# A change to a kernel

A Trainium2 kernel in Tile. Each change is traced through the code before it is run; then its result is given, and at the end why.

## The inputs

From the reference program:

~~~python
D_MODEL = 1024
BATCH = 1
SEQ = 1024
DEPTH = 1
MIX_WIDTH = D_MODEL
CONV_CH = MIX_WIDTH // 2
RWKV_CH = MIX_WIDTH - CONV_CH
RWKV_HEAD = 64
RWKV_HEADS = RWKV_CH // RWKV_HEAD
CONV_WIDTH = 31
LORA_W = 64
LORA_A = 64
LORA_G = 128
RWKV_PROJ = 3 * RWKV_CH + LORA_W + LORA_A + LORA_G
IN_PROJ = 2 * CONV_CH + RWKV_PROJ
RWKV_SPLITS = [RWKV_CH, 2 * RWKV_CH, 3 * RWKV_CH, 3 * RWKV_CH + LORA_W, 3 * RWKV_CH + LORA_W + LORA_A]
PEER_HEADS = 8
PEER_NKEYS = 128
PEER_EXPERTS = PEER_NKEYS * PEER_NKEYS
PEER_DQ = 256
PEER_TOPK = 16
PEER_CHUNK = 128
RMS_EPS = 1e-6
LN_EPS = 1e-5
GN_EPS = 64e-5
kernel_name = 'hymba_conv_rwkv7_peer_adaln_block'
F32 = jnp.float32
_drawn_inputs = setup_inputs
def setup_inputs(seed: int = 0) -> dict:
    key = jax.random.key(seed)
    ks = iter(jax.random.split(key, 32))
    def nrm(shape, scale):
        return scale * jax.random.normal(next(ks), shape, jnp.float32)
    def gain(shape):
        return 1.0 + nrm(shape, 0.02)
    L = DEPTH
    return {
        'x': nrm((BATCH, SEQ, D_MODEL), 1.0),
        'c': nrm((BATCH, D_MODEL), 1.0),
        'ada_w': nrm((L, D_MODEL, 6 * D_MODEL), D_MODEL ** -0.5),
        'ada_b': nrm((L, 6 * D_MODEL), 0.02),
        'norm_mix_g': gain((L, D_MODEL)),
        'w_in': nrm((L, D_MODEL, IN_PROJ), D_MODEL ** -0.5),
        'conv_dw_w': nrm((L, CONV_WIDTH, CONV_CH), CONV_WIDTH ** -0.5),
        'conv_dw_b': nrm((L, CONV_CH), 0.02),
        'conv_ln_w': gain((L, CONV_CH)),
        'conv_ln_b': nrm((L, CONV_CH), 0.02),
        'rwkv_mu': jax.random.uniform(next(ks), (L, RWKV_PROJ), jnp.float32),
        'rwkv_w0': jax.random.uniform(next(ks), (L, RWKV_CH), jnp.float32, -6.0, 1.0),
        'rwkv_w2': nrm((L, LORA_W, RWKV_CH), 0.5 * LORA_W ** -0.5),
        'rwkv_a0': nrm((L, RWKV_CH), 0.1),
        'rwkv_a2': nrm((L, LORA_A, RWKV_CH), 0.5 * LORA_A ** -0.5),
        'rwkv_g2': nrm((L, LORA_G, RWKV_CH), LORA_G ** -0.5),
        'rwkv_k_k': 0.85 + nrm((L, RWKV_CH), 0.02),
        'rwkv_k_a': gain((L, RWKV_CH)),
        'rwkv_r_k': nrm((L, RWKV_HEADS, RWKV_HEAD), 0.1),
        'rwkv_gn_w': gain((L, RWKV_CH)),
        'rwkv_gn_b': nrm((L, RWKV_CH), 0.02),
        'w_out': nrm((L, MIX_WIDTH, D_MODEL), MIX_WIDTH ** -0.5),
        'norm_ffn_g': gain((L, D_MODEL)),
        'peer_w_q': nrm((L, D_MODEL, PEER_HEADS * PEER_DQ), D_MODEL ** -0.5),
        'peer_sub_keys': nrm((L, PEER_HEADS, 2, PEER_NKEYS, PEER_DQ // 2), (PEER_DQ // 2) ** -0.5),
        'peer_u': nrm((L, PEER_EXPERTS, D_MODEL), D_MODEL ** -0.5),
        'peer_v': nrm((L, PEER_EXPERTS, D_MODEL), (PEER_HEADS * PEER_TOPK) ** -0.5),
        'final_g': gain((D_MODEL,)),
    }
def setup_inputs(seed=0):
    import zlib
    import numpy as np
    out = dict(_drawn_inputs(seed))
    spreads = {}
    factors = {'ada_b': 3.018,
     'norm_mix_g': 5.505,
     'conv_dw_b': 64.0,
     'conv_ln_w': 64.0,
     'conv_ln_b': 64.0,
     'rwkv_w2': 18.248,
     'rwkv_a0': 5.381,
     'rwkv_k_k': 24.2,
     'rwkv_k_a': 3.486,
     'rwkv_gn_w': 64.0,
     'rwkv_gn_b': 64.0,
     'norm_ffn_g': 64.0,
     'final_g': 9.455,
     'peer_w_q': 3.251,
     'peer_sub_keys': 3.223,
     'peer_u': 3.934,
     'peer_v': 3.241}
    for name, (base, spread) in spreads.items():
        noise = np.random.default_rng([zlib.crc32(name.encode()), seed]).standard_normal(out[name].shape)
        drawn = base * np.exp(spread * noise) if base else spread * noise
        out[name] = __import__('jax').numpy.asarray(drawn.astype(out[name].dtype))
    for name, factor in factors.items():
        out[name] = (out[name] * factor).astype(out[name].dtype)
    return out
~~~

## The kernel

This version passes the check below. Parts that the changes do not touch are left out, as marked.

~~~python
import math
from contextlib import ExitStack
import concourse.bass as bass
import concourse.tile as tile
from concourse import mybir
from concourse.masks import make_identity
from concourse._compat import with_exitstack
F32 = mybir.dt.float32
F32R = mybir.dt.float32r
I32 = mybir.dt.int32
U32 = mybir.dt.uint32
AF = mybir.ActivationFunctionType
# ... lines 13 to 20 left out
C = 64
NH = 8
TOPK = 16
def _groups():
    out, ends, n = [], [], 0
    for lo, hi in ((0, TOPK // 2), (TOPK // 2, TOPK)):
        for a in range(hi):
            b0, b1 = lo // (a + 1), hi // (a + 1)
            if b0 == b1:
                continue
# ... lines 31 to 47 left out
               ("dw_w", 4 * TAPS), ("ada_b", 48)):
    COLS[_n] = (_o, _w)
    _o += _w
NCOL = _o
MACROS = [128, 128, 256, 256, 256]
GATHER = (0, 2, 6, 7)
GE = 4
RUN_EXPERTS = True
# ... lines 56 to 66 stand in the diff
    __slots__ = ("eng", "fn", "a", "k", "outs", "ins", "dur", "lag", "dma")
    def __init__(self, eng, fn, a, k, outs, ins, dur, lag, dma=0.0):
        self.eng, self.fn, self.a, self.k, self.outs, self.ins = eng, fn, a, k, outs, ins
        self.dur, self.lag, self.dma = dur, lag, dma
class Wait:
    __slots__ = ("cond",)
    def __init__(self, cond):
        self.cond = cond
# ... lines 75 to 81 left out
class Eng:
    def __init__(self, name, eng):
        self._n, self._e = name, eng
    def __getattr__(self, m):
        fn = getattr(self._e, m)
        n = self._n
        def make(*a, **k):
            aps = [x for x in a if _isap(x)] + [x for x in k.values() if _isap(x)]
            out = k.get("out", a[0] if a else None)
            outs = [out.name]
            if n == "PE":
                mov = a[2] if len(a) > 2 else k["in_"]
                cols = _free(mov)
                st = a[1]
                cols = max(cols, _free(st))
                if m == "transpose" or (int(st.shape[0]) <= 64 and _free(st) <= 64):
                    dur = cols * 0.85
                elif mov.dtype == F32:
                    dur = cols * 1.68
                else:
                    dur = max(cols * 0.422, 107)
# ... lines 103 to 122 left out
                if "accum_out" in k or m == "tensor_tensor_reduce":
# ... lines 124 to 137 left out
class Issue:
# ... lines 139 to 145 left out
        self.over = set()
        self.by = {}
        self.bias = {}
        self.ahead = {}
# ... lines 150 to 152 left out
    def tile(self, pool, shape, dt, name, tag, bufs):
        t = pool.tile(shape, dt, name=name, tag=tag, bufs=bufs)
        ring = self.rings.setdefault((id(pool), tag), [])
        if len(ring) >= bufs:
            old = ring.pop(0)
            self.wr[t.name] = self.ac.get(old, 0.0)
            self.by[t.name] = None
        ring.append(t.name)
        return t
# ... lines 162 to 178 left out
        if op.dma and self.cur in self.lead and self.lead[self.cur]():
# ... lines 180 to 190 left out
    def transfer(self, ready, dur):
# ... lines 192 to 195 left out
        for i in range(len(busy)):
            s = max(ready, busy[i][1])
            if i + 1 == len(busy) or s + dur <= busy[i + 1][0]:
                break
# ... lines 200 to 204 left out
    def go(self, streams, until=None):
        until = until or (lambda: all(u in self.over for u in streams))
        heads = self.heads
        while not until():
            best, moved = None, False
            for st in streams:
                if st in self.over:
                    continue
                h = heads.get(st)
                while h is None or (isinstance(h, Wait) and h.cond()):
                    h = next(st, self)
                    moved = True
                    if h is self:
                        self.over.add(st)
                        break
                heads[st] = h
                if h is self or isinstance(h, Wait):
                    continue
                s = self.start(h) + self.bias.get((st, h.eng), 0.0)
                if best is None or s < best[0] - 1e-9:
                    best = (s, st)
            if best is None and moved:
                continue
            if best is None:
                assert until(), "streams wait for each other: " + " ".join(u.__name__ for u in streams if u not in self.over)
                break
            st = self.cur = best[1]
# ... lines 232 to 238 stand in the diff
    V, A, PE, G = Eng("DVE", nc.vector), Eng("ACT", nc.scalar), Eng("PE", nc.tensor), Eng("POOL", nc.gpsimd)
    def LD(out, in_):
        nb = _free(out) * 4 * int(out.shape[0])
        return Op("SP", nc.sync.dma_start, (out, in_), {}, [out.name], [in_.name, out.name], 60, 0, dma=nb / 360.0)
# ... lines 243 to 249 stand in the diff
    psumD = ctx.enter_context(tc.tile_pool(name="psumD", bufs=1, space=PSUM))
    psumC = ctx.enter_context(tc.tile_pool(name="psumC", bufs=1, space=PSUM))
    sel = ctx.enter_context(tc.tile_pool(name="sel", bufs=1))
    first = ExitStack()
    const1 = first.enter_context(tc.tile_pool(name="const1", bufs=1))
    act = first.enter_context(tc.tile_pool(name="act", bufs=1))
    rw = first.enter_context(tc.tile_pool(name="rw", bufs=1))
    gts = first.enter_context(tc.tile_pool(name="gts", bufs=1))
    psum = first.enter_context(tc.tile_pool(name="psum", bufs=1, space=PSUM))
    def tl(pool, shape, name, tag=None, bufs=1, dt=F32):
        return iss.tile(pool, shape, dt, name, tag or name, bufs)
    def pA():
        return tl(psum, [128, 512], "pA", bufs=PSA)
    def pB(shape=(128, 4, 128)):
        return tl(psum, list(shape), "pB", bufs=3)
    def pC():
        return tl(psumC, [128, 512], "pC", bufs=1)
# ... lines 267 to 270 left out
    def dump(name, ap):
        if dbg is not None and name in dbg:
            nc.sync.dma_start(dbg[name], ap)
    NT = sum(MACROS) // 128
    GT_ = [i for i in range(NT) if i in GATHER]
    DT_ = [i for i in range(NT) if i not in GATHER]
    ND = len(DT_)
    NTD = 128 * ND
    WB = 4
    SB = 2
    XB = 3
    CB = {}
    done = DoneDict(xblk=0, taps=0, s=0, sused=0, xs=0, yin=0, ymt=0, conv=0, B=0, ym=0, sel=0, ada=0, fetch=0, used=0, lock=0, G=0)
    def soonest(*ways):
        return min(ways, key=lambda w: iss.free.get(w[-2]._n, 0.0) + w[-1])[0]
# ... lines 286 to 293 left out
    ident = const.tile([128, 128], F32, name="ident")
# ... lines 295 to 304 left out
    vec.tensor_scalar(oneh64, oneh, 1.0 / 64, None, op0=ALU.mult)
    def select(out, src, pattern, base, cm, op, fill=0.0):
        gps.affine_select(out=out, in_=src, pattern=pattern, base=base, channel_multiplier=cm,
# ... lines 308 to 310 left out
    scr = iss.tile(gat, [128, 128], F32, "scr", "row", ROWS)
    scr2 = iss.tile(gat, [128, 128], F32, "scr2", "row", ROWS)
# ... lines 313 to 325 left out
    for half in range(2):
        hs = slice(64 * half, 64 * half + 64)
        select(scr2[:, 0:C], scr[:, 0:C], [[1, C]], 64 * half, -1, ALU.is_gt)
        vec.tensor_copy(gmask[hs, 0, :], scr2[hs, 0:C])
        select(scr2[:, C:2 * C], scr[:, C:2 * C], [[1, C]], 64 * half, -1, ALU.is_ge)
        vec.tensor_copy(gmask[hs, 1, :], scr2[hs, C:2 * C])
    idc = const1.tile([128, C], F32, name="idc")
    vec.tensor_copy(idc[0:64], ident[0:64, 0:64])
# ... lines 334 to 343 stand in the diff
    for k in range(NLEV):
        vec.tensor_scalar(m1, pidx, k, None, op0=ALU.arith_shift_right)
        vec.tensor_scalar(m2, sidx, k, 1, op0=ALU.arith_shift_right, op1=ALU.bitwise_or)
        vec.tensor_tensor(lmask[:, k, :], m1, m2, op=ALU.is_equal)
        vec.tensor_scalar(m2, sidx, k, None, op0=ALU.arith_shift_right)
        vec.tensor_tensor(m1, m1, m2, op=ALU.not_equal)
        vec.tensor_tensor(lmask[:, k, :], lmask[:, k, :], m1, op=ALU.mult)
# ... lines 351 to 356 left out
    for i, e in enumerate((RMS_EPS, LN_EPS, GN_EPS)):
# ... lines 358 to 360 left out
    vec.tensor_scalar(onemu, cv("mu"), -1.0, 1.0, op0=ALU.mult, op1=ALU.add)
    oneka = const1.tile([128, 4], F32, name="oneka")
    vec.tensor_scalar(oneka, cv("k_a"), -1.0, 1.0, op0=ALU.mult, op1=ALU.add)
# ... lines 364 to 368 left out
    sc_bc = iss.tile(gat, [128, 8, 128], F32, "sc_bc", "u2", 1)
# ... lines 370 to 372 left out
    a_ffn = const.tile([128, 8], F32, name="a_ffn")
    SH1, SC1, GT1, SH2, SC2, GT2 = (modc[:, 8 * i:8 * i + 8] for i in range(6))
# ... lines 375 to 380 left out
    def weights(src, wtag):
        wt = []
# ... lines 383 to 386 left out
    def ada_dve(ns, wtag, ps_of, rowpool):
        for n in ns:
            row = tl(*rowpool)
            for k in range(KB):
                wt = tl(act if wtag == "A" else sel, [128, 512], "wt" + wtag, bufs=WB)
# ... lines 392 to 400 left out
    def ada_chunks(ns, wtag, ps_of, rowpool):
        for n in ns:
            ps = ps_of()
            for k in range(KB):
                wt = tl(act if wtag == "A" else sel, [128, 512], "wt" + wtag, bufs=WB)
                yield LD(wt, ada_w[n, :, k])
                yield PE.matmul(ps, sc_bc[:, k, :], wt, start=k == 0, stop=k == KB - 1)
            row = tl(*rowpool)
# ... lines 409 to 415 left out
        yield A.activation(out, x, AF.Abs_reciprocal_sqrt, bias=epsc[eps] if eps else 0.0)
        yield V.scalar_tensor_tensor(t, x, eps, out, op0=ALU.add, op1=ALU.mult)
        yield V.scalar_tensor_tensor(t, t, -0.5, out, op0=ALU.mult, op1=ALU.mult)
        yield V.scalar_tensor_tensor(out, t, 1.5, out, op0=ALU.add, op1=ALU.mult)
    def mods(x, acol, shcol, n, pool, tag, ps):
        yield from norm(x, n, pool, tag, ps)
        yield from affine(x, acol, shcol)
    def norm(x, n, pool, tag, ps, wide=None):
        if wide is not None:
            yield A.activation(wide, x, AF.Square)
        for k in range(KB):
            if wide is None:
                sq = tl(pool, [128, n], "sq" + tag)
                yield A.activation(sq, x[:, k, :], AF.Square)
            yield PE.matmul(ps[:, :n], onesD, sq if wide is None else wide[:, k, :], start=k == 0, stop=k == KB - 1)
        rs = tl(sel, [128, n], "rsC", tag="qT") if tag == "C" else tl(pool, [128, n], "rs" + tag)
        sq = tl(pool, [128, n], "sq" + tag)
        yield from rsqrt(rs, sq, ps[:, :n], RMS_EPS)
        kn = 1024 // n
        for k in range(0, KB, kn):
            yield V.tensor_tensor(x[:, k:k + kn, :], x[:, k:k + kn, :],
                                  rs.unsqueeze(1).to_broadcast([128, kn, n]), op=ALU.mult)
    def affine(x, acol, shcol):
        for k in range(KB):
            if shcol is not None:
                yield A.activation(x[:, k, :], x[:, k, :], AF.Identity, scale=acol[:, k:k + 1],
                                   bias=shcol[:, k:k + 1])
            else:
                yield A.activation(x[:, k, :], x[:, k, :], AF.Copy, scale=acol[:, k:k + 1])
    xT_v = xT.rearrange("(k p) t -> p k t", p=128)
    outT_v = outT.rearrange("(k p) t -> p k t", p=128)
    XS, YM, YIN, SC, SEL = {}, {}, {}, {}, {}
    def stream_a():
        u = tl(act, [128, 8, 256], "uA")[:, :, :MACROS[0]]
        yield LD(u, xT_v[:, :, 0:MACROS[0]])
        wide = tl(act, [128, 8, 128], "sqw", tag="xs", bufs=XB) if MACROS[0] == 128 else None
# ... lines 452 to 457 left out
        t0 = 0
# ... lines 459 to 461 left out
    def macro_a(t0, n, u):
        nt, i0 = n // 128, t0 // 128
# ... lines 464 to 469 left out
        xs = []
# ... lines 471 to 473 left out
        def proj(b):
            wt = yield from weights(w_in[b], "A")
# ... lines 476 to 503 left out
    def stream_l():
        t0 = 0
# ... lines 506 to 508 left out
    def macro_l(t0, n):
        nt, i0 = n // 128, t0 // 128
# ... lines 511 to 516 left out
        ps = pL()[:, :n]
# ... lines 518 to 520 left out
        yield V.tensor_tensor(cb, cb, rs.unsqueeze(1).to_broadcast([128, 4, n]), op=ALU.subtract)
        ps = pL()[:, :n]
# ... lines 523 to 528 left out
        yield V.tensor_tensor(cb, cb, rs.unsqueeze(1).to_broadcast([128, 4, n]), op=ALU.mult)
# ... lines 530 to 539 left out
        ps = pL()[:, :n]
# ... lines 541 to 547 left out
        yield A.activation(o, ps, AF.Identity, bias=cv("dw_b", c, 1))
# ... lines 549 to 560 left out
    def stream_taps(kind):
        t0 = 0
# ... lines 563 to 580 left out
        return tl(rw, list(shape), name, tag=tag)
# ... lines 582 to 584 left out
    def rwkv_tile(i):
        yield Wait(have(i, 1))
        xs = XS[i]
# ... lines 588 to 594 left out
        yield V.tensor_tensor(z, pz, w0b, op=ALU.add)
# ... lines 596 to 606 left out
        for hh in range(2):
# ... lines 608 to 615 left out
            yield A.activation(pmid[:, s2, :], pc.rearrange("p q a (c t) -> p q a c t", c=2)[:, :, 1, :, 0], AF.Exp,
                               scale=-1.0)
# ... lines 618 to 627 left out
        yield PE.matmul(pn, oneh, t1, start=True, stop=True)
# ... lines 629 to 637 left out
        gs = rt("gs", shape=(128, 128))
        yield A.activation(gs, gl, AF.Sigmoid)
        AR = rt("AR", shape=(128, 4, 2, 128))
        BK = rt("BK", shape=(128, 4, 2, 2, C))
# ... lines 642 to 762 left out
        for c in range(2):
# ... lines 764 to 781 left out
            yield A.copy(y[:, :, ct], py)
            yield V.tensor_tensor(Sc, Sc, psn, op=ALU.add)
            yield V.tensor_tensor(S, Sc, pend[:, :, c:c + 1].to_broadcast([128, 4, 64]), op=ALU.mult)
        pm = pB()
        yield PE.matmul(pm, oneh64, y, start=True, stop=True)
# ... lines 787 to 789 left out
        pv = pB()
        yield PE.matmul(pv, oneh64, sq, start=True, stop=True)
        rs = rt("yrs", "kk")
        yield from rsqrt(rs, sq, pv, GN_EPS)
# ... lines 794 to 797 left out
        for p in range(4):
            yield V.scalar_tensor_tensor(y[:, p, :], y[:, p, :], cv("gn_w", p, 1), bon[:, p, :],
                                         op0=ALU.mult, op1=ALU.add)
        yield Wait(lambda: done["ymt"] > i)
        for p in range(4):
            yield V.scalar_tensor_tensor(YM[i][:, 4 + p, :], y[:, p, :], cv("gn_b", p, 1), pg[:, p, :],
                                         op0=ALU.add, op1=ALU.mult)
    def stream_c():
        yield Wait(lambda: done["yin"])
        yield from ada_dve(range(4, 12), "C", pC, (sel, [128, 512], "adarow", "qT"))
        yield V.scalar_tensor_tensor(a_ffn, SC2, 1.0, cv("g_ffn"), op0=ALU.add, op1=ALU.mult)
        done["ada"] = 1
        t0 = 0
        for n in MACROS:
            yield from macro_c(t0, n)
            t0 += n
    def macro_c(t0, n):
# ... lines 815 to 822 stand in the diff
                for k in range(KB):
                    yield PE.matmul(ps[:, i * 128:(i + 1) * 128], wt(k), YM[i0 + i][:, k, :],
                                    start=k == 0, stop=k == KB - 1)
            yield V.scalar_tensor_tensor(u2[:, b, :], ps, GT1[:, b:b + 1], u2[:, b, :], op0=ALU.mult, op1=ALU.add)
        for i in range(i0, i0 + nt):
            dump("ym%d" % (128 * i), YM[i])
        done["ym"] = i0 + nt
        st = []
        for i in range(nt):
            dump("x1%d" % (t0 + 128 * i), u2[:, :, i * 128:(i + 1) * 128])
            s = dict(x1d=tl(dram, [128, 8, 128], "x1d", bufs=NT))
            if i0 + i in GT_:
# ... lines 835 to 856 stand in the diff
            for j in range(2):
                wt = yield from weights(w_q[2 * h + j], "C")
                ps = pC()[:, :n]
                for k in range(KB):
                    yield PE.matmul(ps, wt(k), u2[:, k, :], start=k == 0, stop=k == KB - 1)
                yield A.copy(qT[:, j, :n], ps)
            for i in range(nt):
                ps = pC()
                for j in range(2):
                    yield PE.matmul(ps[:, j * 128:(j + 1) * 128], qT[:, j, i * 128:(i + 1) * 128], kt[:, j, :],
                                    start=True, stop=True)
                yield Wait(lambda: done["sused"] >= done["s"] - 1)
                s = SC[done["s"]] = tl(sel, [128, 2, 128], "s", bufs=2)
                yield A.copy(s, ps[:, 0:256].rearrange("p (j n) -> p j n", j=2))
                done["s"] += 1
    def stream_d():
        t0 = 0
        for n in MACROS:
            nt, i0 = n // 128, t0 // 128
            t0 += n
            yield Wait(lambda: i0 + nt - 1 in SEL)
            st = [SEL[i0 + i] for i in range(nt)]
            for s in st:
                s.update(sv=tl(sel, [128, NH, 2, TOPK], "sv", bufs=2),
                         si=tl(sel, [128, NH, 2, TOPK], "si", bufs=2, dt=U32))
            hg = HG[min(i0, len(HG) - 1)]
            for h0 in range(0, NH, hg):
                for h in range(h0, h0 + hg):
                    for i in range(nt):
                        k = done["sused"]
                        yield Wait(lambda: done["s"] > k)
                        s = SC.pop(k)
# ... lines 889 to 891 left out
                for i in range(nt):
# ... lines 893 to 902 left out
    def select_experts(st, i, h0, hg):
        hs = slice(h0, h0 + hg)
        sv, si = st["sv"][:, hs], st["si"][:, hs]
        sf = tl(sel, [128, NH, 2, TOPK], "sf", tag="oh", bufs=2)[:, 0:hg]
        yield G.tensor_scalar(sf[:, :, 0, :], si[:, :, 0, :], 128.0, None, op0=ALU.mult)
        yield G.tensor_copy(sf[:, :, 1, :], si[:, :, 1, :])
        cand = tl(sel, [128, NH, NCAND], "cand")
        cidx = tl(sel, [128, NH, NCAND], "cidx")
        for eng, dst, src in ((V, cand, sv), (G, cidx, sf)):
            o = 0
            for a, na, b, nb in GROUPS:
                yield eng.tensor_tensor(dst[:, 0:hg, o:o + na * nb].rearrange("p h (a b) -> p h a b", b=nb),
                                        src[:, :, 0, a:a + na].unsqueeze(3).to_broadcast([128, hg, na, nb]),
                                        src[:, :, 1, b:b + nb].unsqueeze(2).to_broadcast([128, hg, na, nb]),
                                        op=ALU.add)
                o += na * nb
        best = tl(sel, [128, NH, TOPK], "best")
        pos = tl(sel, [128, NH, TOPK], "pos", dt=U32)
        pf = tl(sel, [128, NH, TOPK], "pf")
        ohs = []
        def lookup(h):
            yield G.tensor_copy(pf[:, h, :], pos[:, h, :])
            for q in range(2):
                ks = slice(8 * q, 8 * q + 8)
                nc_ = (NCAND8, NCAND)[q]
                oh = tl(sel, [128, 8, NCAND], "oh", bufs=2)[:, :, 0:nc_]
                yield V.tensor_tensor(oh, pf[:, h, ks].unsqueeze(2).to_broadcast([128, 8, nc_]),
                                      iota[:, 0:nc_].unsqueeze(1).to_broadcast([128, 8, nc_]), op=ALU.is_equal)
                yield G.tensor_tensor(oh, oh, cidx[:, h:h + 1, 0:nc_].to_broadcast([128, 8, nc_]), op=ALU.mult)
                ohs.append((pf[:, h, ks], oh))
        def looked_up():
            while ohs:
                o, oh = ohs.pop(0)
                yield V.tensor_reduce(o, oh, axis=AX.X, op=ALU.add)
        for h in range(hg):
            yield from top16(cand[:, h, :], best[:, h, :], pos[:, h, :], NCAND8, NCAND)
            yield from looked_up()
            yield from lookup(h)
        yield from looked_up()
# ... lines 942 to 948 stand in the diff
        for h in range(0, hg, 2):
            yield G.tensor_copy(st["idx"][(h0 + h) // 2], pf[:, h:h + 2, :])
            st["n"] = 16 * (h0 + h + 2)
        gate = st["gate"][:, hs]
        best = best[:, 0:hg]
        yield V.tensor_tensor(gate, best, best[:, :, 0:1].to_broadcast([128, hg, TOPK]), op=ALU.subtract)
        yield A.activation(gate, gate, AF.Exp)
        gsum = tl(sel, [128, NH, 1], "gsum")[:, 0:hg]
# ... lines 957 to 962 stand in the diff
        dump("gate%d" % (128 * i), st["gate"])
        if i in GT_:
            return
        gate = st["gate"]
        yield Wait(lambda: done["G"] >= DT_.index(i) - SB + 1)
        st["selT"] = tl(gts, [128, 3, 128], "selT", bufs=SB)
        ia = tl(sel, [128, 2, 128], "ia", tag="oh", bufs=2, dt=I32)
        for q in range(4):
            idx = st["idx"][q].rearrange("p h k -> p (h k)")
            qs = slice(32 * q, 32 * q + 32)
            yield V.tensor_scalar(ia[:, 0, qs], idx, 7, None, op0=ALU.arith_shift_right)
            yield V.tensor_scalar(ia[:, 1, qs], idx, 127, None, op0=ALU.bitwise_and)
        fa = tl(sel, [128, 2, 128], "fa", tag="oh", bufs=2)
        yield G.tensor_copy(fa, ia)
        yield lock()
        done["lock"] = 1
        ps = pD()
        for j in range(2):
            yield PE.transpose(ps[:, j * 128:(j + 1) * 128], fa[:, j, :], ident)
        yield PE.transpose(ps[:, 256:384], gate.rearrange("p h k -> p (h k)"), ident)
        yield A.copy(st["selT"], ps[:, 0:384].rearrange("p (j t) -> p j t", j=3))
        done["lock"] = 0
    ONE = []
    none = dict(made=[0, 0], used=[0, 0])
    def stream_g():
        for m, i in enumerate(DT_):
            yield Wait(lambda: done["sel"] > i)
            selT = SEL[i]["selT"]
            for ch in range(8):
                late = int(done["yin"] == NT)
                qs = 4 if late else 2
                for t in range(16 * ch, 16 * ch + 16, qs):
                    yield Wait(lambda: none["used"][late] >= none["made"][late] - 1)
                    none["made"][late] += 1
                    if late:
                        b = tl(act, [128, 4, 128], "oneb2", tag="wtA", bufs=WB)
# ... lines 999 to 1003 left out
                    eb = soonest((G, 580 * qs + 875 * qs * (ea is G)), (A, 445 * qs * GAP),
                                 (V, (195 * qs + 256 * qs * (ea is V)) * GVP))
                    for r in range(qs):
                        yield ea.tensor_scalar(a[:, r, :], iota, selT[:, 0, t + r:t + r + 1],
                                               selT[:, 2, t + r:t + r + 1], op0=ALU.is_equal, op1=ALU.mult)
                        if eb is A:
                            yield A.activation(b[:, r, :], iota, AF.Abs, scale=-1.0, bias=selT[:, 1, t + r:t + r + 1])
# ... lines 1011 to 1013 left out
                    if eb is A:
                        yield A.activation(b, b, AF.Relu, scale=-1.0, bias=1.0)
                    for r in range(qs):
                        ONE.append((a, b, r, late, r == qs - 1))
            done["G"] = m + 1
    def stream_h():
        for m in range(ND):
            for ch in range(8):
# ... lines 1022 to 1026 left out
                for q0 in range(0, 16, 4):
# ... lines 1028 to 1032 left out
                        done["lock"] = 1
                        ps = pD()
                    ps = ps.rearrange("p (q i) -> p q i", q=4)
                    for q in range(4):
                        a, b, r, kind, end = ONE.pop(0)
                        yield PE.matmul(ps[:, q, :], b[:, r, :], a[:, r, :], start=True, stop=True)
                        none["used"][kind] += end
                    yield A.copy(stg[:, :, q0:q0 + 4].rearrange("p i t -> p t i"), ps)
# ... lines 1041 to 1134 stand in the diff
                    yield PE.transpose(pcd[k // 4][:, k % 4 * 128:k % 4 * 128 + 128], acc[:, k, :], ident)
                for k in range(8):
                    yield V.scalar_tensor_tensor(x1[:, k, :], pcd[k // 4][:, k % 4 * 128:k % 4 * 128 + 128],
                                                 GT2[:, k:k + 1], x1[:, k, :], op0=ALU.mult, op1=ALU.add)
                yield A.activation(acc[:, 0:4], x1[:, 0:4], AF.Square)
                yield A.activation(acc[:, 4:8], x1[:, 4:8], AF.Square)
                ps = pC()
                for k in range(8):
                    yield PE.matmul(ps[:, 0:128], onesD, acc[:, k, :], start=k == 0, stop=k == KB - 1)
                rs = tl(gat, [128, 128], "rsD")
                yield from rsqrt(rs, acc[:, 0, :], ps[:, 0:128], RMS_EPS)
                for k in range(8):
                    yield V.scalar_tensor_tensor(x1[:, k, :], x1[:, k, :], cv("g_fin", k, 1), rs,
                                                 op0=ALU.mult, op1=ALU.mult)
                    if k % 4 == 3:
                        yield LD(outT_v[:, k - 3:k + 1, 128 * i:128 * i + 128], x1[:, k - 3:k + 1])
                continue
            for h in range(4):
                x1 = tl(gat, [128, 2, 128], "x1")
                yield LD(x1, SEL[i]["x1d"][:, 2 * h:2 * h + 2, :])
# ... lines 1155 to 1157 left out
                for k in range(2):
                    yield PE.transpose(ps[:, k * 128:(k + 1) * 128], acc[:, 2 * h + k, :], ident)
                for k in range(2):
                    kk = 2 * h + k
                    yield V.scalar_tensor_tensor(acc[:, kk, :], ps[:, k * 128:(k + 1) * 128], GT2[:, kk:kk + 1],
                                                 x1[:, k, :], op0=ALU.mult, op1=ALU.add)
                done["lock"] = 0
            yield from finish(acc, 128 * i, gat)
    Gd = u2T = None
    if ND:
        Gd = tl(dram, [8 * ND, 128, 2048], "Gd")
        u2T = tl(dram, [128, 8, NTD], "u2T")
    by = dict(b=stream_b, d=stream_d, c=stream_c, a=stream_a, l=stream_l, y=stream_y, g=stream_g, h=stream_h)
    st = {k: by[k]() for k in ORDER if RUN_EXPERTS or k not in "gh"}
    iss.ahead = {(st[k], e): v for (k, e), v in AHEAD.items() if k in st}
    iss.chain = {st[k]: v for k, v in dict(a=lambda: not done["yin"], b=lambda: not done["B"], l=lambda: not done["conv"],
                                           c=lambda: done["s"] < MACROS[0] // 16, d=lambda: not done["sel"]).items()}
    iss.lead = {st["a"]: lambda: not done[LEAD]}
    iss.behind = {st["c"]: lambda: not done["ada"]}
    iss.first = {st[k]: k for k in st}
# ... lines 1178 to 1186 stand in the diff
    prefix = [st[k] for k in ORDER[:i] if k in st] + taps + [st[k] for k in ORDER[i:] if k in st]
    if not ND or not RUN_EXPERTS:
        iss.go(prefix + experts)
        first.close()
        return
    early = [st[k] for k in "abylgh"] + taps
    iss.go(prefix + experts, until=lambda: all(u in iss.over for u in early) and done["ym"] == NT)
    claim["over"] = 1
    first.close()
    dn = ctx.enter_context(tc.tile_pool(name="dn", bufs=1))
    psum2 = ctx.enter_context(tc.tile_pool(name="psum2", bufs=1, space=PSUM))
    NE = 128
    NO = NE // GE * 8
    d = dict(W=0, V=0, H=0, P=0, M=0, C=0, O=0, S=0)
    W_, V_, C_, PH, PO, GT = {}, {}, {}, {}, {}, {}
    accT = tl(dn, [128, 8, NTD], "accT")
    uh = tl(dn, [128, 8, NTD], "uh2", dt=F32R)
    ul = tl(dn, [128, 8, NTD], "ul2", dt=F32R)
    def stream_du():
        for k in range(KB):
            yield LD(accT[:, k, :], u2T[:, k, :])
            yield A.copy(uh[:, k, :], accT[:, k, :])
            yield V.tensor_tensor(ul[:, k, :], accT[:, k, :], uh[:, k, :], op=ALU.subtract)
        d["U"] = 1
        for e in range(NE):
            w = tl(dn, [128, 8, 128], "w", bufs=2)
            yield LD(w, peer_uT[e])
            yield Wait(lambda: d["H"] >= e - 1)
            wh = tl(dn, [128, 8, 128], "wh", bufs=2, dt=F32R)
            wl = tl(dn, [128, 8, 128], "wl", bufs=2, dt=F32R)
            yield A.copy(wh, w)
            yield G.tensor_tensor(wl, w, wh, op=ALU.subtract)
# ... lines 1219 to 1225 stand in the diff
            yield Wait(lambda: d["O"] >= n - 1)
            vh = tl(dn, [128, GE, 128], "vh", bufs=2, dt=F32R)
            vl = tl(dn, [128, GE, 128], "vl", bufs=2, dt=F32R)
            yield A.copy(vh, v)
            yield G.tensor_tensor(vl, v, vh, op=ALU.subtract)
            V_[n] = (vh, vl)
            d["V"] = n + 1
    def stream_mm():
        for n in range(NE + 1):
            if n < NE:
                yield Wait(lambda: d["W"] > n and d["P"] >= n - 1)
                wh, wl = W_.pop(n)
                PH[n] = ps = tl(psum2, [128, 512], "ph", bufs=2)[:, :NTD]
                m = 0
                for a, b in ((wh, uh), (wl, uh), (wh, ul)):
# ... lines 1241 to 1244 left out
            if n % GE == 0 and n:
                yield Wait(lambda: d["C"] >= n)
                for o in range(8 * (n // GE - 1), 8 * (n // GE)):
                    yield Wait(lambda: d["V"] > o and d["S"] >= o - 3)
                    vh, vl = V_.pop(o)
                    PO[o] = ps = tl(psum2, [128, 512], "po", bufs=4)[:, :NTD]
                    m = 0
                    for j in range(GE):
                        ch, cl = C_[n - GE + j]
                        for a, b in ((vh, ch), (vl, ch), (vh, cl)):
                            yield PE.matmul(ps, a[:, j, :], b, start=m == 0, stop=m == 3 * GE - 1)
                            m += 1
                    d["O"] = o + 1
    def stream_dg():
        hc = 4 * ND
        for m in range(NE // 4 + 1):
            half = 1 - m % 2
# ... lines 1262 to 1264 left out
            src = Gd[half * hc:half * hc + hc, :, e0 * 16:e1 * 16].rearrange("c p a -> p c a")
# ... lines 1266 to 1287 left out
    def stream_sum():
        x1, ps, sq = None, None, None
# ... lines 1290 to 1295 left out
        for n in range(NO):
            kk = n % 8
            if n == NO - 8:
                yield Wait(lambda: d["W"] == NE)
                x1 = [tl(dn, [128, 2, NTD], "x1f", tag=("w", "wh")[q // 2], bufs=2) for q in range(4)]
                for q in range(4):
                    for m, i in enumerate(DT_):
                        yield LD(x1[q][:, :, m * 128:m * 128 + 128], SEL[i]["x1d"][:, 2 * q:2 * q + 2, :])
            yield Wait(lambda: d["O"] > n)
            if n < 8:
                yield V.tensor_copy(accT[:, kk, :], PO.pop(n))
            elif n < NO - 8:
                yield V.tensor_tensor(accT[:, kk, :], accT[:, kk, :], PO.pop(n), op=ALU.add)
            else:
                xk = x1[kk // 2][:, kk % 2, :]
                yield V.tensor_tensor(accT[:, kk, :], accT[:, kk, :], PO.pop(n), op=ALU.add)
                yield V.scalar_tensor_tensor(xk, accT[:, kk, :], GT2[:, kk:kk + 1], xk, op0=ALU.mult, op1=ALU.add)
# ... lines 1313 to 1319 left out
        yield from rsqrt(rs, accT[:, 0, :], ps, RMS_EPS)
        for kk in range(8):
            xk = x1[kk // 2][:, kk % 2, :]
            if kk % 8 in (2, 5):
                yield A.activation(xk, xk, AF.Copy, scale=cv("g_fin", kk, 1))
                yield G.tensor_tensor(xk, xk, rs, op=ALU.mult)
            else:
                yield V.scalar_tensor_tensor(xk, xk, cv("g_fin", kk, 1), rs, op0=ALU.mult, op1=ALU.mult)
# ... lines 1328 to 1334 stand in the diff
    def colv(a, n):
        return a.reshape(n, 128).T
    order = [8 + i for i in range(14)]
    for i in range(4):
        order += [i, 4 + i]
    def blocks(w):
        return w.reshape(8, 128, -1, 128).transpose(2, 1, 0, 3)
    dww = f["conv_dw_w"][0].T.reshape(4, 128, TAPS).transpose(1, 0, 2).reshape(128, 4 * TAPS)
# ... lines 1343 to 1350 left out
    d = {
        "xT": f["x"][0].T,
        "cols": np.concatenate([parts[n] for n in COLS], axis=1),
        "ada_w": f["ada_w"][0].reshape(8, 128, 12, 512).transpose(2, 1, 0, 3),
        "w_in": blocks(f["w_in"][0])[order],
        "w0": f["rwkv_w0"],
        "w2a2": np.concatenate([f["rwkv_w2"][0], f["rwkv_a2"][0]], axis=0),
        "g2": f["rwkv_g2"][0],
# ... lines 1359 to 1366 stand in the diff
def kernel(**inputs):
    import numpy as _np
    import concourse.bacc as _bacc
    from concourse.bass_utils import run_bass_kernel_spmd as _run
    nc = _bacc.Bacc("TRN2", target_bir_lowering=False, num_devices=1)
    arrays, args = {}, []
    for name, a in layout(inputs).items():
# ... lines 1374 to 1376 left out
    with tile.TileContext(nc, schedule_with_timeline_sim=True) as tc:
        block_kernel(tc, *args)
    r = _run(nc, [arrays], core_ids=[0])
    return _np.ascontiguousarray(r.results[0]["out_0_dram"].T)[None]
~~~

## The check

Each version is built for the chip and then run in the instruction-level simulator with its race detector on. The run must end, and the outputs must be finite and agree with the reference within bounds. A version can fail by a data race, a semaphore race, a deadlock, NaN or inf, wrong values, a read of memory that it has not written, or a refusal by the build. The simulator fills memory that was never written with NaN and refuses most reads of bytes that still belong to an earlier tile. Tile gives a tile its slot at its first write; tiles of one tag take their slots in the order in which the code first writes them, while other ready work may be reordered; a deadlock over slots is found when the kernel is built. The race detector takes semaphore waits and drains, with what follows from them, as order. Queue order serves between TensorE's matmuls and transposes, except in the row-tile case below; on another engine it does not order a compute instruction's write after an earlier compute instruction's read, whatever the distance. It also counts as data races, when nothing orders them, two engines on one PSUM bank and 32-partition quadrant, reads included; two matmuls from different row tiles of one tiling mode into one bank and quadrant; and two Pool instructions in which different Q7 cores both read or both write the same 16 partitions, the cores being counted from each operand's start partition. A wait on an engine's compute instruction covers its earlier compute instructions. Most reads of SBUF or PSUM bytes last written under another tensor's name are refused, padding included.

## Change 1, to the kernel above

~~~diff
--- before.py
+++ after.py
@@ -56,11 +56,12 @@
 BIAS = {("use", "DVE"): 1500.0, ("useg", "POOL"): 0.0, ("a", "PE"): 0.0}
 DoneDict = dict
 ORDER = "blaghdcy"
-ROWS, PSA, CONV = 4, 2, "vvgg"
+ROWS, PSA, CONV = 3, 2, "vvgg"
 HG = (2, 8)
 AHEAD = {("fetch", None): 1000, ("b", None): 300, ("d", None): 300}
 FIRST = dict(a=3000, b=2000, l=1500, c=500, d=1000)
 LEAD = "xs"
+HU = 2
 USEG = 1000.0
 GVP, GAP = 1.5, 1.0
 class Op:
@@ -232,7 +233,7 @@
             self.run(heads[st])
             heads[st] = None
 @with_exitstack
-def block_kernel(ctx, tc, xT, cols, ada_w, w_in, w0, w2a2, g2, w_out, w_q, keysT, peer_u, peer_v, peer_uT, outT, dbg=None):
+def block_kernel(ctx, tc, xT, cols, ada_w, w_in, w0, w2a2, g2, w_out, w_q, keysT, peer_uv, peer_uT, outT, dbg=None):
     nc = tc.nc
     iss = Issue()
     iss.tc = tc
@@ -243,7 +244,7 @@
     def GA(out, src, idx):
         return Op("POOL", nc.gpsimd.indirect_dma_start, (),
                   dict(out=out, out_offset=None, in_=src, in_offset=bass.IndirectOffsetOnAxis(ap=idx, axis=0)),
-                  [out.name], [idx.name, out.name], 1050, 0, dma=1460.0)
+                  [out.name], [idx.name, out.name], 1050, 0, dma=2920.0)
     const = ctx.enter_context(tc.tile_pool(name="const", bufs=1))
     gat = ctx.enter_context(tc.tile_pool(name="gat", bufs=1))
     dram = ctx.enter_context(tc.tile_pool(name="dram", bufs=1, space=DRAM))
@@ -334,10 +335,8 @@
     vec.tensor_copy(idc[64:128], ident[64:128, 64:128])
     NLEV = int(math.log2(C))
     lmask = const1.tile([128, NLEV, C], I32, name="lmask")
-    pidx = iss.tile(gat, [128, C], I32, "pidx", "row", ROWS)
-    sidx = iss.tile(gat, [128, C], I32, "sidx", "row", ROWS)
-    m1 = iss.tile(gat, [128, C], I32, "m1", "row", ROWS)
-    m2 = iss.tile(gat, [128, C], I32, "m2", "row", ROWS)
+    work = iss.tile(gat, [128, 4, C], I32, "work", "row", ROWS)
+    pidx, sidx, m1, m2 = (work[:, k] for k in range(4))
     gps.iota(pidx, pattern=[[0, C]], base=0, channel_multiplier=1)
     gps.iota(sidx, pattern=[[1, C]], base=0, channel_multiplier=0)
     vec.tensor_scalar(pidx, pidx, C - 1, None, op0=ALU.bitwise_and)
@@ -815,8 +814,22 @@
         nt, i0 = n // 128, t0 // 128
         u2 = tl(sel, [128, 8, 256], "uC")[:, :, :n]
         yield LD(u2, xT_v[:, :, t0:t0 + n])
-        yield Wait(lambda: done["B"] >= i0 + nt and done["conv"] >= i0 + nt)
-        for b in range(8):
+        yield Wait(lambda: done["conv"] >= i0 + nt)
+        if not t0:
+            for half in range(2):
+                if half:
+                    yield Wait(lambda: done["B"] >= i0 + nt)
+                for b in range(8):
+                    wt = tl(sel, [128, 4, 128], "wtC", bufs=WB)
+                    yield LD(wt, w_out[b][:, 4 * half:4 * half + 4])
+                    ps = pC()[:, :n]
+                    for i in range(nt):
+                        for k in range(4):
+                            yield PE.matmul(ps[:, i * 128:(i + 1) * 128], wt[:, k, :], YM[i0 + i][:, 4 * half + k, :],
+                                            start=k == 0, stop=k == 3)
+                    yield V.scalar_tensor_tensor(u2[:, b, :], ps, GT1[:, b:b + 1], u2[:, b, :], op0=ALU.mult, op1=ALU.add)
+        yield Wait(lambda: done["B"] >= i0 + nt)
+        for b in range(8) if t0 else ():
             wt = yield from weights(w_out[b], "C")
             ps = pC()[:, :n]
             for i in range(nt):
@@ -835,22 +848,26 @@
                 s["u2d"] = tl(dram, [128, 1024], "u2d", bufs=NT)
             yield LD(s["x1d"], u2[:, :, i * 128:(i + 1) * 128])
             st.append(s)
-        yield from mods(u2, a_ffn, SH2, n, sel, "C", pC())
-        for i in range(nt):
-            if i0 + i in DT_:
-                m = DT_.index(i0 + i) * 128
-                yield LD(u2T[:, :, m:m + 128], u2[:, :, i * 128:(i + 1) * 128])
-                continue
-            for h in range(2):
-                ps = pC()
-                for k in range(4):
-                    yield PE.transpose(ps[:, k * 128:(k + 1) * 128], u2[:, h * 4 + k, i * 128:(i + 1) * 128], ident)
-                uh = tl(sel, [128, 512], "uh", tag="qT")
-                yield A.copy(uh, ps)
-                yield LD(st[i]["u2d"][:, h * 512:(h + 1) * 512], uh)
+        wide = tl(gat, [128, 2, 8, 128], "sqw2", tag="row", bufs=ROWS)[:, 0] if not t0 and n == 128 else None
+        yield from norm(u2, n, sel, "C", pC(), wide)
+        yield from affine(u2, a_ffn, SH2)
         for i in range(nt):
             SEL[i0 + i] = st[i]
         for h in range(NH):
+            if h == HU:
+                for i in range(nt):
+                    if i0 + i in DT_:
+                        m = DT_.index(i0 + i) * 128
+                        yield LD(u2T[:, :, m:m + 128], u2[:, :, i * 128:(i + 1) * 128])
+                        continue
+                    for q in range(2):
+                        ps = pC()
+                        for k in range(4):
+                            yield PE.transpose(ps[:, k * 128:(k + 1) * 128], u2[:, q * 4 + k, i * 128:(i + 1) * 128], ident)
+                        uh = tl(sel, [128, 512], "uh", tag="qT")
+                        yield A.copy(uh, ps)
+                        yield LD(st[i]["u2d"][:, q * 512:(q + 1) * 512], uh)
+                    st[i]["put"] = 1
             kt = tl(sel, [128, 2, 128], "kt")
             yield LD(kt, keysT[h])
             qT = tl(sel, [128, 2, 256], "qT")
@@ -942,7 +959,7 @@
         pool, nb = (gat, 3) if i in GT_ else (sel, 1)
         if not h0:
             if i in GT_ and RUN_EXPERTS:
-                yield Wait(lambda: done["used"] >= 256 * (GT_.index(i) - 2))
+                yield Wait(lambda: done["used"] >= 128 * (GT_.index(i) - 2))
             st["gate"] = tl(pool, [128, NH, TOPK], "gate", bufs=nb)
             st["idx"] = [tl(pool, [128, 2, TOPK], "idx%d" % q, bufs=nb, dt=I32) for q in range(4)]
             st["n"] = 0
@@ -957,6 +974,7 @@
         yield V.tensor_reduce(gsum, gate, axis=AX.X, op=ALU.add)
         yield V.reciprocal(gsum, gsum)
         yield V.tensor_tensor(gate, gate, gsum.to_broadcast([128, hg, TOPK]), op=ALU.mult)
+        st["gates"] = 16 * (h0 + hg)
     def selected(st, i):
         for q in range(4):
             dump("idx%d_%d" % (128 * i, q), st["idx"][q])
@@ -1041,94 +1059,73 @@
                     if not late:
                         done["lock"] = 0
                 yield LD(Gd[m * 8 + ch], stg.rearrange("p i t -> p (i t)"))
-    ROW, USED = {}, set()
-    claim = dict(n=0, end=0, left=0, over=0)
+    ROW, DOT, USED, U2 = {}, {}, set(), {}
+    claim = dict(n=0, over=0)
     def stream_fetch():
         for m, i in enumerate(GT_):
-            for half, src in enumerate((peer_u, peer_v)):
-                for j in range(128):
-                    n = (2 * m + half) * 128 + j
-                    yield Wait(lambda: (n < ROWS or n - ROWS in USED) and i in SEL and SEL[i].get("n", 0) > j)
-                    ROW[n] = tl(gat, [128, 1024], "row", bufs=ROWS)
-                    yield GA(ROW[n], src, SEL[i]["idx"][j // 32][:, j // 16 % 2, j % 16:j % 16 + 1])
-                    done["fetch"] = n + 1
+            for j in range(128):
+                n = m * 128 + j
+                yield Wait(lambda: (n < ROWS or n - ROWS in USED) and i in SEL and SEL[i].get("n", 0) > j)
+                ROW[n] = tl(gat, [128, 2048], "row", bufs=ROWS)
+                yield GA(ROW[n], peer_uv, SEL[i]["idx"][j // 32][:, j // 16 % 2, j % 16:j % 16 + 1])
+                done["fetch"] = n + 1
     def finish(x1, t0, pool):
         yield lock()
         done["lock"] = 1
         yield from mods(x1, cv("g_fin"), None, 128, pool, "D", pD())
         done["lock"] = 0
         yield LD(outT_v[:, :, t0:t0 + 128], x1)
-    def rows_dve(do):
-        while claim["n"] < claim["end"]:
-            yield Wait(lambda: done["fetch"] > claim["n"] or claim["n"] == claim["end"])
-            if claim["n"] == claim["end"]:
-                break
-            n = claim["n"]
-            claim["n"] += 1
-            yield from do(n % 128, ROW.pop(n))
-            USED.add(n)
-            claim["left"] -= 1
-        yield Wait(lambda: not claim["left"])
-        done["used"] = claim["end"]
+    def stream_use():
+        for m, i in enumerate(GT_):
+            yield Wait(lambda: done["fetch"] > m * 128 and SEL[i].get("put") and claim["n"] >= m * 128)
+            u2 = tl(gat, [128, 1024], "u2")
+            yield LD(u2, SEL[i]["u2d"])
+            U2[m] = u2
+            while claim["n"] < (m + 1) * 128:
+                yield Wait(lambda: done["fetch"] > claim["n"] or claim["n"] == (m + 1) * 128)
+                if claim["n"] == (m + 1) * 128:
+                    break
+                n = claim["n"]
+                claim["n"] += 1
+                hj = tl(gat, [128, 1], "hj", bufs=2 * ROWS)
+                row = ROW[n][:, 0:1024]
+                yield V.tensor_tensor_reduce(row, row, u2, 1.0, 0.0, ALU.mult, ALU.add, hj)
+                DOT[n] = hj
     def stream_useg():
         while True:
-            yield Wait(lambda: claim["over"] or (claim["n"] < claim["end"] and done["fetch"] > claim["n"]
+            yield Wait(lambda: claim["over"] or (claim["n"] // 128 in U2 and done["fetch"] > claim["n"]
                                                  and iss.free["POOL"] + USEG < iss.free["DVE"]))
             if claim["over"]:
                 return
             n = claim["n"]
             claim["n"] += 1
-            row = ROW.pop(n)
-            j = n % 128
-            if n // 128 % 2 == 0:
-                yield G.tensor_tensor(row, row, claim["u2"], op=ALU.mult)
-                yield A.activation(row, row, AF.Copy, accum_out=claim["hg"][:, j:j + 1])
-                claim["hn"] += 1
-            else:
-                scale = claim["hh"][:, j:j + 1]
-                if not claim["an"]:
-                    claim["an"] = 1
-                    yield A.activation(claim["accg"], row, AF.Copy, scale=scale)
+            hj = tl(gat, [128, 1], "hj", bufs=2 * ROWS)
+            row = ROW[n][:, 0:1024]
+            yield G.tensor_tensor(row, row, U2[n // 128], op=ALU.mult)
+            yield A.activation(row, row, AF.Copy, accum_out=hj)
+            DOT[n] = hj
+    def stream_add():
+        for m, i in enumerate(GT_):
+            acc = None
+            for j in range(128):
+                n = m * 128 + j
+                yield Wait(lambda: n in DOT and SEL[i].get("gates", 0) > j)
+                if acc is None:
+                    acc = tl(gat, [128, 8, 128], "acc")
+                    accf = acc.rearrange("p k t -> p (k t)")
+                    gate = SEL[i]["gate"].rearrange("p h k -> p (h k)")
+                hj = DOT.pop(n)
+                row = ROW.pop(n)[:, 1024:2048]
+                yield A.activation(hj, hj, AF.Gelu)
+                yield V.tensor_tensor(hj, hj, gate[:, j:j + 1], op=ALU.mult)
+                if j:
+                    yield V.scalar_tensor_tensor(accf, row, hj, accf, op0=ALU.mult, op1=ALU.add)
                 else:
-                    yield A.activation(row, row, AF.Copy, scale=scale)
-                    yield G.tensor_tensor(claim["accg"], claim["accg"], row, op=ALU.add)
-            USED.add(n)
-            claim["left"] -= 1
-    def stream_use():
-        for m, i in enumerate(GT_):
-            yield Wait(lambda: done["fetch"] > 2 * m * 128)
-            u2 = tl(gat, [128, 1024], "u2")
-            yield LD(u2, SEL[i]["u2d"])
-            hh = tl(gat, [128, 128], "hh")
-            hg = tl(gat, [128, 128], "hg")
-            yield V.memset(hh, 0.0)
-            yield V.memset(hg, 0.0)
-            claim.update(end=(2 * m + 1) * 128, left=128, u2=u2, hg=hg, hn=0)
-            def dot(j, row):
-                yield V.tensor_tensor_reduce(row, row, u2, 1.0, 0.0, ALU.mult, ALU.add, hh[:, j:j + 1])
-            yield from rows_dve(dot)
-            if claim["hn"]:
-                yield V.tensor_tensor(hh, hh, hg, op=ALU.add)
-            yield A.activation(hh, hh, AF.Gelu)
-            yield Wait(lambda: done["sel"] > i)
-            yield V.tensor_mul(hh, hh, SEL[i]["gate"].rearrange("p h k -> p (h k)"))
-            acc = tl(gat, [128, 8, 128], "acc")
-            accf = acc.rearrange("p k t -> p (k t)")
-            claim.update(end=(2 * m + 2) * 128, left=128, hh=hh, an=0)
-            if not claim["over"]:
-                claim["accg"] = tl(gat, [128, 1024], "accg")
-            new = [True]
-            def add(j, row):
-                if new[0]:
-                    yield V.tensor_scalar(accf, row, hh[:, j:j + 1], None, op0=ALU.mult)
-                else:
-                    yield V.scalar_tensor_tensor(accf, row, hh[:, j:j + 1], accf, op0=ALU.mult, op1=ALU.add)
-                new[0] = False
-            yield from rows_dve(add)
-            if claim["an"]:
-                yield V.tensor_tensor(accf, accf, claim["accg"], op=ALU.add)
+                    yield V.tensor_scalar(accf, row, hj, None, op0=ALU.mult)
+                USED.add(n)
+                done["used"] = n + 1
             if m == len(GT_) - 1 and claim["over"]:
-                x1 = tl(gat, [128, 8, 128], "x1l", tag="row", bufs=ROWS)
+                x1 = tl(gat, [128, 2, 8, 128], "x1l", tag="row", bufs=ROWS)[:, 0]
                 yield LD(x1, SEL[i]["x1d"])
                 pcd = [pC(), pD()]
                 for k in range(8):
@@ -1178,9 +1175,9 @@
     iss.bias = {(st[k], e): v for (k, e), v in BIAS.items() if k in st}
     experts = []
     if RUN_EXPERTS:
-        experts = [stream_fetch(), stream_use(), stream_useg()]
-        iss.ahead.update({(e, k[1]): v for k, v in AHEAD.items() for e, n in zip(experts, ("fetch", "use", "useg")) if n == k[0]})
-        iss.bias.update({(experts[1], "DVE"): BIAS["use", "DVE"], (experts[2], "POOL"): BIAS["useg", "POOL"]})
+        experts = [stream_fetch(), stream_add(), stream_use(), stream_useg()]
+        iss.ahead.update({(e, k[1]): v for k, v in AHEAD.items() for e, n in zip(experts, ("fetch", "add", "use", "useg")) if n == k[0]})
+        iss.bias.update({(experts[1], "DVE"): BIAS["use", "DVE"], (experts[2], "DVE"): BIAS["use", "DVE"], (experts[3], "POOL"): BIAS["useg", "POOL"]})
     taps = [stream_taps(k) for k in "pgv" if k in CONV]
     iss.ahead.update({(t, k[1]): v for k, v in AHEAD.items() for t in taps if k[0] == "taps"})
     i = ORDER.index("l")
@@ -1219,7 +1216,7 @@
             W_[e] = (wh, wl)
             d["W"] = e + 1
     def stream_dv():
-        pv = peer_v.rearrange("(g j e) (q f) -> g q e j f", j=GE, e=128, q=8)
+        pv = peer_uv[:, 1024:2048].rearrange("(g j e) (q f) -> g q e j f", j=GE, e=128, q=8)
         for n in range(NO):
             v = tl(dn, [128, GE, 128], "v", bufs=3)
             yield LD(v, pv[n // 8, n % 8])
@@ -1328,7 +1325,7 @@
             for m, t, w in runs:
                 yield LD(outT_v[:, kk, t:t + w], xk[:, m:m + w])
     iss.go(experts + [st["d"], st["c"], stream_mm(), stream_post(), stream_sum(), stream_dg(), stream_du(), stream_dv()])
-_ARGS = ["xT", "cols", "ada_w", "w_in", "w0", "w2a2", "g2", "w_out", "w_q", "keysT", "peer_u", "peer_v", "peer_uT"]
+_ARGS = ["xT", "cols", "ada_w", "w_in", "w0", "w2a2", "g2", "w_out", "w_q", "keysT", "peer_uv", "peer_uT"]
 def layout(inputs):
     import numpy as np
     f = {k: np.asarray(v) for k, v in inputs.items()}
@@ -1359,8 +1356,7 @@
         "w_out": blocks(f["w_out"][0]),
         "w_q": blocks(f["peer_w_q"][0]),
         "keysT": f["peer_sub_keys"][0].transpose(0, 3, 1, 2),
-        "peer_u": f["peer_u"][0],
-        "peer_v": f["peer_v"][0],
+        "peer_uv": np.concatenate([f["peer_u"][0], f["peer_v"][0]], axis=1),
         "peer_uT": f["peer_u"][0].reshape(128, 128, 8, 128).transpose(0, 3, 2, 1),
     }
     return {k: np.ascontiguousarray(d[k]) for k in _ARGS}
~~~

### Trace

1. Hunks in diff order.
 - Constants: ROWS 4→3, HU=2 added.
 - Signature: `peer_uv` replaces `peer_u` and `peer_v`. The GA cost figure doubles.
 - Setup: `pidx, sidx, m1, m2` become slices of one "row" tile, `work`.
 - macro_c: the first macro splits the w_out product into two k halves. norm gets a `wide` tile of tag "row". The u2T/u2d stores move to h == HU, then `put` is set.
 - select_experts: the used threshold goes 256→128, and `gates` is set.
 - Expert streams: one gather of 2048 floats per expert; `stream_use`/`stream_useg` do dots into `hj` (6 bufs), and `stream_add` does gelu, gate and accumulate.
 - The stream list, the `pv` view, `_ARGS` and layout follow.

2. Setup ring, tag "row", 3 slots. `scr` and `scr2` take two and `work` [128,4,64] I32 takes the third. iota writes work[:,0] and work[:,1]; m1 and m2 are written in the k loop before they are read. Each slice is [128,64] with unit inner step. The `gmask` reads of scr2 stand before `work`. Whether omitted lines 313 to 325 add row tiles cannot be seen.

3. `peer_uv` layout is [16384, 2048], u in 0:1024 and v in 1024:2048. GA indexes axis 0 and fills row [128,2048], 8192 bytes per partition. `peer_uv[:, 1024:2048].rearrange("(g j e) (q f) -> g q e j f", ...)` has 1024 = 8·128 columns and 16384 = 32·4·128 rows; the row step becomes 2048. Index n//8 reaches 31 for NO = 256. The DMA source keeps a contiguous last dim of 128. The argument list, signature and layout dictionary hold the same names in the same order.

4. First macro, n = 128, nt = 1. Does half 0 read bytes of YM nobody has written? It reads `YM[0][:, 0:4, :]` after `done["conv"] >= 1`. Stream b writes `YM[i][:, 4 + p, :]`, so the other four blocks belong to the conv side, whose writing lines are omitted. Half 1 reads blocks 4 to 7 after `done["B"] >= 1`. Weights are [128,4,128], 2 KiB, the same size as the [128,512] tiles that `ada_dve` writes under "wtC". Each PSUM group starts at k == 0 and stops at k == 3; V adds ps·GT1 into u2 twice, which sums to the full product. GT1 was emitted by `ada_dve(range(4, 12))`. The psumC slot is free across the B wait, since the scalar_tensor_tensor of b = 7 has been emitted by then. `for b in range(8) if t0 else ()` parses as a conditional iterable and skips the old loop only for t0 = 0.

5. `wide` = [:,0] of [128,2,8,128], so [128,8,128]; ACT Square writes all 1024 elements, and PE reads wide[:,k,:]. Its order in tag "row": after work and before ROW[0], because fetch waits for `i in SEL` and n > j, and SEL is filled after norm. ROW[0], ROW[1], ROW[2] then take slots whose accessors are all emitted.

6. Moved stores. Is u2T read too early by `stream_du`? Phase one ends when `done["ym"] == NT`, which is set in the last macro before its h loop. That macro holds tiles 6 and 7, both in GATHER. Tiles 1, 3, 4, 5 belong to macros that have finished their h loop by then, so all of u2T has been written. `uh` takes tag "qT" with one slot at h = 2, after the matmuls of h = 1 that read qT. The loop variable is q, so h is kept. `stream_use` waits for `SEL[i].get("put")` before loading u2d. For tile 0, c reaches h = 2 as d consumes s; d's only used-wait there is `>= 128 * -2`, open.

7. Row cycle. n = 0,1,2 are gathered freely. n = 3 needs 0 in USED: add(0) needs DOT[0] and gates > 0. With hg = 2, `n` becomes 32 and, a few operations later, `gates` becomes 32; neither needs a row. Middle n = 200: row 197 has been fully emitted. Last n = 511: the same. idx is present for j under `n > j`, and the gate column under `gates > j`. `gates` is set after the multiply by 1/gsum.

8. hj: can six slots run out? Live n span at most three values, as fetch(n) requires add(n-3) emitted. Even when useg's ACT write comes after a later DVE write, no older accessor is outstanding beyond these three. Each hj is written in full ([128,1]) by the reduce or by accum_out before Gelu. The old code zeroed hh and hg, but it also added both whole arrays with unclaimed columns, so zeros were needed there for that reason. The reduce takes 0.0 as its initial value. Whether accum_out overwrites its destination rests on the instruction; the Trainium skill's activation tables page describes it as the sum along the free dim and names no destination operand to be read.

9. Claims. useg claims only if `claim["n"] // 128 in U2`; at 128 it stops until U2[1] exists. Use leaves its loop at 128. Question: new u2 has one slot; may it be loaded while useg holds n = 127 unissued? Fetch > 128 only proves add(125), so LD of new u2 may be emitted before G reads the old one. Then LD waits for the old tile's release, which depends on G's multiply. That multiply needs row 127, already gathered, and nothing of new u2. There is no cycle, and the name keeps the old bytes until its last access.

10. Row halves: dot overwrites 0:1024, add reads 1024:2048 of the same tile. Pool, ACT and DVE accesses are tile accesses with tracked semaphores. `scalar_tensor_tensor(accf, row, hj, accf)` has both SBUF inputs at partition 0. Pool touches SBUF only. j = 0 writes all of accf. acc has one slot; finish or the tail ends its use within the same stream.

11. gate/idx with three bufs: GT index 3 reuses index 0 and waits for `used >= 128`, tile 0 wholly consumed. `x1l` takes a row slot after add(511), of the same 8 KiB size. pC in the tail follows the last selection, so c has finished.

12. Space: row 16→24 KiB, accg −4, hh/hg −1, hj under 1 KiB: about 3 to 4 KiB more in gat. The total cannot be formed from the printed lines. Parts of the new stream list: ahead and bias are keyed to matching indices, and a head held by useg survives into the second go.

13. Weighing: no certain fault emerges. The riskiest new access is the reload of u2 under a pending Pool read, closed by slot release depending on all accessors; next comes the u2d load, closed by `put`. Residual risks are space and the unseen lines. The forecast is that the version passes.

Verdict before the run: it passes the check (chance of passing: 80 in 100).

### Result

The version passed the check.

## Why change 1 passed

A near version deadlocked:

~~~text
DeadlockException: Deadlock detected!
Tile m2_140 (needed by I-145, InstTensorScalarPtr from kernel.py::347) is waiting for a slot of tag 'row' of pool 'gat' (bufs=3); all of that tag's slots are held by m1_139, pidx_137, sidx_138.
Tile kt_5253 (needed by I-5254, InstDMACopy from kernel.py::179) is waiting for a slot of tag 'kt' (without tag= or offset=, a tile's tag is its name) of pool 'sel' (bufs=1); all of that tag's slots are held by kt_4709.
Tile uC_7434 (needed by I-7435, InstDMACopy from kernel.py::179) is waiting for a slot of tag 'uC' (without tag= or offset=, a tile's tag is its name) of pool 'sel' (bufs=1); all of that tag's slots are held by uC_3296.
[cut]
~~~

From that version to this one:

~~~diff
--- before.py
+++ after.py
@@ -336,8 +336,6 @@
     NLEV = int(math.log2(C))
     lmask = const1.tile([128, NLEV, C], I32, name="lmask")
-    pidx = iss.tile(gat, [128, C], I32, "pidx", "row", ROWS)
-    sidx = iss.tile(gat, [128, C], I32, "sidx", "row", ROWS)
-    m1 = iss.tile(gat, [128, C], I32, "m1", "row", ROWS)
-    m2 = iss.tile(gat, [128, C], I32, "m2", "row", ROWS)
+    work = iss.tile(gat, [128, 4, C], I32, "work", "row", ROWS)
+    pidx, sidx, m1, m2 = (work[:, k] for k in range(4))
     gps.iota(pidx, pattern=[[0, C]], base=0, channel_multiplier=1)
     gps.iota(sidx, pattern=[[1, C]], base=0, channel_multiplier=0)
~~~

The change lowers `ROWS` from 4 to 3, and the mask setup is where the near version broke. `pidx`, `sidx`, `m1` and `m2` are all live inside the `NLEV` loop. With k = 0, `m2` is first written while `m1` must still feed `lmask[:, k, :]`, and `pidx` and `sidx` are read again in every later trip.

As four tiles of tag "row" they need four slots. The near version's message says this: m2_140 waits for tag 'row' (bufs=3), held by m1_139, pidx_137 and sidx_138. Their remaining reads come after m2's first write, so no slot is released. The kernel before the change had the same four tiles and was protected by `ROWS` = 4. The kt and uC entries are likely consequences.

The passing version writes `work = iss.tile(gat, [128, 4, C], I32, "work", "row", ROWS)` and slices it. This is one slot, using 4·64·4 = 1024 bytes per partition against 8192 for a gathered row. Each slice is written before it is read.

The deciding rule comes from the message and the stated Tile behaviour: a tile takes its slot at its first write, and the slot frees only after all accesses to its holder.

On a chip. No chip run of this version is shown, and a pass in the simulator leaves that open.

The trace in hindsight. Step 2 holds the deciding fact: `work` takes one of three slots and its slices are written before they are read. It never says that four separate tiles would lock the ring, and step 13 names the `u2` reload as the riskiest access instead, so the main risk is closed only by its facts.



Step 2 (lines between `scr` and `gmask`) and step 4 (the writer of YM blocks 0 to 3) rested on left-out lines, step 8 on the unprinted behaviour of `accum_out`, step 12 on a space total that cannot be formed. The pass settles these for the checker: the build found space, and neither unwritten bytes nor a slot cycle turned up.

To carry over. When a change lowers the slot count of a shared tag, count for every user of that tag, setup code included, how many of its tiles are still to be read when the next one is first written.
